# A change to a kernel

A Trainium2 kernel in raw Bass for eight cores. Each change is traced through the code before it is run; then its result is given, and at the end why.

## The inputs

From the reference program:

~~~python
D_MODEL = 1024
BATCH = 1
SEQ = 16384
DEPTH = 1
HEAD_DIM = 64
ATTN_GROUPS = ((128, 1), (512, 4), (2048, 16))
HEADS_PER_GROUP = 4
N_ATTN_HEADS = HEADS_PER_GROUP * len(ATTN_GROUPS)
ATTN_WIDTH = N_ATTN_HEADS * HEAD_DIM
ATTN_OUT_WIDTH = HEADS_PER_GROUP * HEAD_DIM
POOL_WINDOWS = (2, 4, 8, 16)
POOL_GROUP_WIDTH = D_MODEL // 16
POOL_WIDTH = POOL_GROUP_WIDTH * len(POOL_WINDOWS)
N_BRANCHES = 2
IN_WIDTH = 3 * ATTN_WIDTH + POOL_WIDTH + N_BRANCHES * D_MODEL
FFN_HIDDEN = -(-8 * D_MODEL // (3 * 256)) * 256
ROPE_THETA = 10000.0
EPS = 1e-6
NEG_INF = -1e30
kernel_name = "hybrid_dilated_attn_pool_gated_swiglu"
def setup_inputs(seed: int = 0) -> dict:
    key = jax.random.key(seed)
    ks = jax.random.split(key, 13)
    f32 = jnp.float32
    def w(k, shape, fan_in):
        return jax.random.normal(k, shape, f32) * (fan_in ** -0.5)
    def gain(k, n):
        return 1.0 + 0.1 * jax.random.normal(k, (DEPTH, n), f32)
    return {
        "x": jax.random.normal(ks[0], (BATCH, SEQ, D_MODEL), f32),
        "g_pre_mix": gain(ks[1], D_MODEL),
        "w_in": w(ks[2], (DEPTH, D_MODEL, IN_WIDTH), D_MODEL),
        "w_pool_mix": w(ks[3], (DEPTH, len(POOL_WINDOWS), POOL_GROUP_WIDTH, POOL_GROUP_WIDTH), POOL_GROUP_WIDTH),
        "pool_scale": gain(ks[4], POOL_WIDTH),
        "w_proj_attn": w(ks[5], (DEPTH, ATTN_OUT_WIDTH, D_MODEL), ATTN_OUT_WIDTH),
        "w_proj_pool": w(ks[6], (DEPTH, POOL_WIDTH, D_MODEL), POOL_WIDTH),
        "w_out": w(ks[7], (DEPTH, D_MODEL, D_MODEL), D_MODEL),
        "g_post_mix": gain(ks[8], D_MODEL),
        "g_pre_ffn": gain(ks[9], D_MODEL),
        "w_gate_up": w(ks[10], (DEPTH, D_MODEL, 2 * FFN_HIDDEN), D_MODEL),
        "w_down": w(ks[11], (DEPTH, FFN_HIDDEN, D_MODEL), FFN_HIDDEN),
        "g_post_ffn": gain(ks[12], D_MODEL),
    }
~~~

## The kernel

This version passes the check below. Parts that the changes do not touch are left out, as marked.

~~~python
import numpy as np
import concourse.bass as bass
import concourse.mybir as mybir
from concourse.bass_utils import run_bass_kernel_spmd
F32 = mybir.dt.float32
BF16 = mybir.dt.bfloat16
AF = mybir.ActivationFunctionType
ALU = mybir.AluOpType
NCORES = 8
S = 16384
D = 1024
T = S // NCORES
NT = T // 128
HT = 2048
FF = 2816
NJ = FF // 128
EPS = 1e-6
KB = 1024
DEBUG_TAPS = False
class Ev:
    __slots__ = ("sem", "val")
    def __init__(self, sem, val):
        self.sem = sem
        self.val = val
class Eng:
    def __init__(self, name):
        self.name = name
        self.ops = []
        self.meta = []
        self.sem = None
        self.count = 0
        self.seen = {}
# ... lines 33 to 46 left out
    def op(self, fn, waits=(), signal=True):
        self.wait(*waits)
        if signal:
            self.count += 1
            sem, val = self.sem, self.count
            self.meta.append(("inc", id(sem), 1))
            self.ops.append(lambda e, fn=fn, sem=sem: fn(e).then_inc(sem, 1))
            return Ev(sem, val)
        self.ops.append(lambda e, fn=fn: fn(e))
        return None
    def last(self):
        return Ev(self.sem, self.count) if self.count else None
    def dma(self, out, in_, dsem, waits=(), **kw):
        self.wait(*waits)
        dsem.count += 16
        sem = dsem.sem
        self.meta.append(("inc", id(sem), 16))
        self.ops.append(lambda e, out=out, in_=in_, sem=sem, kw=kw: e.dma_start(out=out, in_=in_, **kw).then_inc(sem, 16))
        return Ev(sem, dsem.count)
class DSem:
    def __init__(self, sem):
        self.sem = sem
        self.count = 0
class Prog:
# ... lines 71 to 83 left out
    def new_sem(self, name):
        cm = self.nc.semaphore(name)
        h = cm.__enter__()
        self._ctx.append(cm)
        return h
    def dsem(self, name):
        return DSem(self.new_sem(name))
    def sb(self, name, shape, dtype, off):
        esz = 2 if dtype == BF16 else 4
        n = 1
        for s_ in shape[1:]:
            n *= s_
        assert off % 32 == 0, (name, off)
        assert off + n * esz <= ARENA_BYTES, (name, off, n * esz)
        self.nsb += 1
        return self.nc.alloc_sbuf_tensor_at("%s_%d" % (name, self.nsb), list(shape), dtype, offset=ARENA_BASE + off)
    def barrier(self):
        evs = [e.last() for e in self.cengs]
        for e in self.engs:
            e.wait(*evs)
# ... lines 104 to 130 left out
            def _(e):
                for f in self.pe.ops:
                    f(e)
            @block.scalar
            def _(e):
                for f in self.act.ops:
                    f(e)
            @block.vector
            def _(e):
                for f in self.dve.ops:
                    f(e)
            @block.gpsimd
            def _(e):
                for f in self.pool.ops:
                    f(e)
            @block.sync
            def _(e):
                for f in self.sp.ops:
                    f(e)
        for cm in reversed(self._ctx):
            cm.__exit__(None, None, None)
ARENA_BASE = 18432
ARENA_BYTES = 229376 - ARENA_BASE
class Ring:
    def __init__(self, items):
        self.items = list(items)
        self.free = [None] * len(self.items)
        self.i = 0
    def get(self):
        k = self.i % len(self.items)
        self.i += 1
        return k, self.items[k], self.free[k]
    def release(self, k, ev):
        self.free[k] = ev
def build_program(taps=(), stop_after=None):
    nc = bass.Bass("TRN2", target_bir_lowering=False)
    def din(name, shape, dt=F32):
        return nc.dram_tensor(name, list(shape), dt, kind="ExternalInput").ap()
# ... lines 169 to 189 left out
    out_d = nc.dram_tensor("out", [T, D], F32, kind="ExternalOutput").ap()
    x1s_d = nc.dram_tensor("x1s", [T, D], F32, kind="Internal").ap()
    tap_d = {}
    for name, shape, dt in taps:
        tap_d[name] = nc.dram_tensor("tap_" + name, list(shape), dt, kind="ExternalOutput").ap()
    P = Prog(nc)
    pe, act, dve, pool, sp = P.pe, P.act, P.dve, P.pool, P.sp
    d_tap = P.dsem("d_tap")
    def tap(name, ap):
        if name not in tap_d:
            return
        P.barrier()
        nd = len(tap_d[name].shape)
        idx = tuple(slice(None) for _ in range(nd))
        evt = sp.dma(tap_d[name][idx], ap, d_tap)
        for e_ in P.engs:
            e_.wait(evt)
    def finish():
        P.barrier()
        P.run()
        pscm.__exit__(None, None, None)
        return nc
    pscm = nc.psum_tensor("ps", [128, 8, 512], F32)
# ... lines 213 to 215 left out
    def take(nbytes):
        nonlocal o
        r = o
        o += (nbytes + 63) // 64 * 64
        return r
# ... lines 221 to 236 left out
    R_HT = take(32 * KB)
    R_K = take(35328)
    R_Q = take(24 * KB)
    R_V = take(36480)
    R_W = take(24 * KB)
    R_WS = take(8 * KB)
    R_ST = take(17 * KB)
    R_ZT = take(8 * KB)
    R_YP = take(8 * KB)
    R_PT = take(4 * KB)
    R_END = o
# ... lines 248 to 252 left out
    KOFF = [1920, 1536, 0]
    qT = P.sb("qT", [128, 6, 2048], BF16, R_Q)
    R_X = R_V + 8 * KB
    v_part = [(0, 16, P.sb("vA0", [128, 16, 4, 64], BF16, R_V)), (16, 48, P.sb("vA1", [128, 32, 4, 64], BF16, R_X)),
              (48, 69, P.sb("vA2", [128, 21, 4, 64], BF16, R_X + 16512))]
    def v_blk(blk):
        for lo, hi, t in v_part:
            if lo <= blk < hi:
                return t[:, blk - lo, :, :]
# ... lines 262 to 273 left out
    def wload(group, out, in_, waits=()):
        if group not in wld_sem:
            wld_sem[group] = P.dsem("d_w_" + group)
        wld_ev[group] = pool.dma(out, in_, wld_sem[group], waits=list(waits))
    def load_wk(g):
        for c in (6 + 2 * g, 7 + 2 * g):
            wload("wk%d" % g, wqk[:, c, :, :], wk_d[c - 6])
    def load_wv(g):
        wload("wv%d" % g, wvr[:, 2 - g, :, :], wv_d[g])
    def load_wq(g):
        for c in (2 * g, 2 * g + 1):
            wload("wq%d" % g, wqk[:, c, :, :], wq_d[c])
# ... lines 286 to 289 left out
    def rstd_chain(ev_ss, col):
        if rstd_mode["act"]:
            e1 = act.op(lambda e: e.activation(out=msA[:, col:col + 1], in_=ssA[:, col:col + 1], func=AF.Sqrt, scale=1.0 / D, bias=EPS), waits=[ev_ss])
            return dve.op(lambda e: e.reciprocal(out=rsA[:, col:col + 1], in_=msA[:, col:col + 1]), waits=[e1])
        e1 = pool.op(lambda e: e.tensor_scalar(out=msA[:, col:col + 1], in0=ssA[:, col:col + 1], scalar1=1.0 / D, scalar2=EPS,
                                               op0=ALU.mult, op1=ALU.add), waits=[ev_ss])
        e2 = pool.op(lambda e: e.tensor_tensor(out=rsA[:, col:col + 1], in0=msA[:, col:col + 1], in1=nhalf[:, :], op=ALU.pow), waits=[e1])
        return e2
    NXB = 10
# ... lines 299 to 304 left out
    def sq_accum(in_ap, col, waits, jl=None, st=None):
        jl = junks if jl is None else jl
        st = junk_st if st is None else st
        k = st["i"] % 2
        st["i"] += 1
        ev = act.op(lambda e: e.activation(out=jl[k][:, :], in_=in_ap, func=AF.Square, accum_out=ssA[:, col:col + 1]),
                    waits=list(waits) + [st["ev"][k]])
        st["ev"][k] = ev
        return ev
# ... lines 314 to 318 left out
    hTc = P.sb("hTc", [128, 8, 512], BF16, R_Q + 16 * KB)
    hTd = P.sb("hTd", [128, 8, 128], BF16, R_X + 14 * KB)
    str_pe = {}
    ev_hc = {}
    NTH = HT // 128
    hTf = P.sb("hTf", [128, 8, 1024], F32, R_HT)
    xld, xcol, xss, xrs, xsc, hev = {}, {}, {}, {}, {}, {}
    def x_buf(i):
        n = i - NTH
        if n < 0:
            return i % NXB, xst[i % NXB][:, :].rearrange("p (a b) -> p a b", a=2)
        if 4 <= n < 8:
            return NXB + n - 4, hTf[:, 2 * (n - 4):2 * (n - 4) + 2, 512:1024]
        return n % 4, xst[n % 4][:, :].rearrange("p (a b) -> p a b", a=2)
    def x_load(i):
        xb, buf = x_buf(i)
        src = xh[i * 128:(i + 1) * 128, :] if i < NTH else xo[(i - NTH) * 128:(i - NTH + 1) * 128, :]
        xld[i] = sp.dma(buf, src.rearrange("p (a b) -> p a b", a=2), d_x[xb], waits=[xst_free[xb]])
    def t_sq(i):
        col = xcol[i] = ss_col[0] % 48
        ss_col[0] += 1
        jk = junk_st["i"] % 2
        junk_st["i"] += 1
        ev = act.op(lambda e: e.activation(out=junks[jk][:, :].rearrange("p (a b) -> p a b", a=2), in_=x_buf(i)[1], func=AF.Square,
                                           accum_out=ssA[:, col:col + 1]), waits=[xld[i], junk_st["ev"][jk]])
        junk_st["ev"][jk] = ev
        if i < NTH:
            xrs[i] = rstd_chain(ev, col)
        else:
            xss[i] = act.op(lambda e: e.activation(out=msA[:, col:col + 1], in_=ssA[:, col:col + 1], func=AF.Sqrt, scale=1.0 / D, bias=EPS), waits=[ev])
    def t_rc(i):
        col = xcol[i]
        xrs[i] = dve.op(lambda e: e.reciprocal(out=rsA[:, col:col + 1], in_=msA[:, col:col + 1]), waits=[xss[i]])
    def t_xs(i, on_act):
        xb, buf = x_buf(i)
        b3, col = i % 3, xcol[i]
        dst = xsb[b3][:, :].rearrange("p (a b) -> p a b", a=2)
        if on_act:
            ev = act.op(lambda e: e.activation(out=dst, in_=buf, func=AF.Copy, scale=rsA[:, col:col + 1]), waits=[xrs[i], xsb_free[b3]])
        else:
            ev = dve.op(lambda e: e.tensor_scalar(out=dst, in0=buf, scalar1=rsA[:, col:col + 1], scalar2=None, op0=ALU.mult),
                        waits=[xrs[i], xsb_free[b3]])
        xst_free[xb] = ev
        xsc[i] = ev
# ... lines 363 to 381 left out
    def t_hc(i):
        c0, c1 = i % 8 * 128, 128 * (i % 4) + 32 * (i // 4)
        ev_hc[i] = act.op(lambda e: e.activation(out=hTc[:, :, c1:c1 + 32], in_=hTs[:, :, c0 + 96:c0 + 128], func=AF.Copy), waits=[hev[i]])
    pj_ring = Ring([2, 3, 4, 5, 6, 7])
    def proj_fm(wfn, rhsfn, n, extra_waits=()):
        k_, bank, fr = pj_ring.get()
        pe.wait(fr, bank_free[bank], *extra_waits)
        ev = None
        for k in range(8):
            ev = pe.op(lambda e, k=k: e.matmul(ps[:, bank, 0:n], lhsT=wfn(k), rhs=rhsfn(k), start=(k == 0), stop=(k == 7)),
                       signal=(k == 7))
        return k_, bank, ev
    RS = R_V + 8 * KB
    cs = [P.sb("cs%d" % i, [128, 2, 512], F32, off) for i, off in enumerate((RS, RS + 4 * KB, R_V, R_V + 4 * KB))]
    qb_t = [P.sb("qb%d" % i, [128, 512], BF16, RS + 8 * KB + i * KB) for i in range(2)]
    t1_t = [P.sb("t1_%d" % i, [128, 512], F32, RS + 10 * KB + i * 2 * KB) for i in range(2)]
    assert RS + 16 * KB <= R_X + 16512
    t2_t = [P.sb("t2b_%d" % i, [128, 512], F32, R_WS + 4 * KB + i * 2 * KB) for i in range(2)]
    d_cs = [P.dsem("d_cs%d" % i) for i in range(4)]
    cs_free = [None] * 4
    cs_left = [0] * 4
    def load_tables(b, col0, nuse):
        assert cs_left[b] == 0
        cs_left[b] = nuse
        sp.dma(cs[b][:, 0, :], cos_d[:, col0:col0 + 512], d_cs[b], waits=[cs_free[b]])
        return b, sp.dma(cs[b][:, 1, :], sin_d[:, col0:col0 + 512], d_cs[b])
    DIL = (1, 4, 16)
    def q_dst(c, b):
        g = c // 2
        if g == 0:
            return qT[:, c, b * 512:(b + 1) * 512]
        n = 512 // DIL[g]
        return qT[:, c, :].rearrange("p (r L) -> p r L", r=DIL[g])[:, :, b * n:(b + 1) * n]
    def k_dst(g, pr, e0, n):
        return kT[g][:, pr, e0 - KOFF[g]:e0 - KOFF[g] + n]
# ... lines 417 to 427 left out
        def form(t):
            return t.rearrange("p (r j) -> p r j", r=16) if g == -3 else t
        def tab_ap(j):
            return cs[csb][:, j, :].rearrange("p (r j) -> p r j", r=16)[:, :, 24:32] if g == -3 else cs[csb][:, j, t0:t0 + n]
# ... lines 432 to 452 left out
    def rope_unit(chunk, src, n, g, tab, dst, waits, t0=0):
        u = rope_state["u"]
        rope_state["u"] += 1
        ub = u % 2
        k_, bank, ev = proj_fm(lambda k: wqk[:, chunk, k, :], lambda k: src[:, k, :], n, waits)
        ev_qb = act.op(lambda e: e.activation(out=qb_t[ub][:, 0:n], in_=ps[:, bank, 0:n], func=AF.Copy),
                       waits=[ev, rope_state["qb_free"][ub]])
        rope_flush()
        rope_state["pending"] = (ub, n, g, bank, k_, ev, ev_qb, tab[0], t0, tab[1], dst)
    sw_tiles = [(R_V, R_V + 4 * KB), (R_END, R_ZT + 6 * KB), (R_WS + 4 * KB, R_V + 6 * KB), (RS + 8 * KB, RS + 12 * KB)]
    t12_t = [P.sb("t12_%d" % i, [128, 2, 512], F32, o12) for i, (o12, _) in enumerate(sw_tiles)]
    t2s_t = [P.sb("t2s_%d" % i, [128, 512], F32, o2) for i, (_, o2) in enumerate(sw_tiles)]
# ... lines 465 to 508 left out
    def blk_idx(g, s_, m):
        if g == 0:
            return 48 if m == 0 else 31 + m
        if g == 1:
            return 49 + s_ if m == 0 else 16 + 4 * s_ + (m - 1)
        return 53 + s_ if m == 0 else s_
    def k_stream(q, pr):
        c0 = q % 2 * 512
        dst = kT[2][:, pr, 512 * q:512 * q + 512].rearrange("p (r L) -> p r L", r=4)
        rope_unit(10 + pr, hTs[:, :, c0:c0 + 512], 512, -1, tab_h[q], dst, [wld_ev["wk2"], [hev[t] for t in range(4 * q, 4 * q + 4)]])
        str_pe[("k", q)] = pe.last()
    def v_stream(r):
        c0 = r % 8 * 128
        v_block(wvr, 2, lambda k: hTs[:, k, c0:c0 + 128], blk_idx(2, r, 0), extra_waits=[wld_ev["wv2"], hev[r]], evac="act" if r % 4 == 0 else "dve")
        str_pe[r] = pe.last()
    def k_halo(g, pr):
        if g:
            dst = kT[1][:, pr, 0:512].rearrange("p (s L) -> p s L", s=4)
            rope_unit(8 + pr, hTc, 512, -2, tab_n, dst, [wld_ev["wk1"], ev_hc[NTH - 1]])
        else:
            rope_unit(6 + pr, hTd, 128, -3, tab_n, kT[0][:, pr, 0:128], [wld_ev["wk0"], ev_hd])
    def v_halo(g, r, evac):
        fn = (lambda k: hTc[:, k, 128 * r:128 * r + 128]) if g else (lambda k: hTd[:, k, :])
        v_block(wvr, g, fn, blk_idx(g, r, 0), extra_waits=[wld_ev["wv%d" % g], ev_hc[NTH - 1], ev_hd], evac=evac)
# ... lines 533 to 600 left out
    def u_halo(c):
        k_, bank, ev = proj_fm(lambda k: wu_t[c][:, k, :], lambda k: hTu[:, k, :], 16, [wld_ev["wu"], ev_hu])
        ev2 = dve.op(lambda e: e.tensor_copy(out=uh[:, c, :], in_=ps[:, bank, 0:16]), waits=[ev])
        pj_ring.release(k_, ev2)
        bank_free[bank] = ev2
    L = 2064
    LH = 1040
# ... lines 608 to 611 left out
    Z0 = P.sb("Z0", [128, 512], F32, R_ZT + 4 * KB)
    assert R_ST + 8256 + 8320 <= R_ZT and RS + 14 * KB + 2056 <= R_X + 16512
    zT = P.sb("zT", [128, 2, 2048], BF16, R_ZT)
    ypool = zT
    ev_X = [[], []]
    def u_unit(c, b):
        k_, bank, ev = proj_fm(lambda k: wu_t[c][:, k, :], lambda k: hT[:, k, b * 512:(b + 1) * 512], 512)
        ev2 = act.op(lambda e: e.activation(out=Xc[c][:, 16 + b * 512:16 + (b + 1) * 512], in_=ps[:, bank, 0:512], func=AF.Copy),
                     waits=[ev])
        pj_ring.release(k_, ev2)
        bank_free[bank] = ev2
        ev_X[c].append(ev2)
    ev_wz = [None, None]
    def pool_mean(c, p0, S, X, t0, n, ev):
        p1 = p0 + 64
        ev = dve.op(lambda e: e.scalar_tensor_tensor(out=zT[p0:p1, c, t0:t0 + n], in0=S, scalar=invw[p0:p1, c:c + 1],
                                                     in1=X[p0:p1, t0 + 16:t0 + 16 + n], op0=ALU.mult, op1=ALU.subtract), waits=[ev])
        if t0 == 0:
            ev = dve.op(lambda e: e.tensor_tensor(out=S[:, 0:16], in0=S[:, 0:16], in1=invc[p0:p1, c, :], op=ALU.mult), waits=[ev])
            ev = dve.op(lambda e: e.tensor_tensor(out=zT[p0:p1, c, 0:16], in0=S[:, 0:16], in1=X[p0:p1, 16:32], op=ALU.subtract), waits=[ev])
        ev_wz[c] = ev
    def window_c0(q):
        X, t0, st = Xc[0], 512 * q, {}
        def y1():
            st[0] = dve.op(lambda e: e.tensor_tensor(out=Y0[:, :], in0=X[:, t0 + 14:t0 + 528], in1=X[:, t0 + 13:t0 + 527], op=ALU.add),
                           waits=ev_X[0] + [ev_wz[0], xst_free[2:4]])
        def z1():
            st[1] = dve.op(lambda e: e.tensor_tensor(out=Z0[64:128, :], in0=Y0[64:128, 2:514], in1=Y0[64:128, 0:512], op=ALU.add), waits=[st[0]])
        return [y1, z1, lambda: pool_mean(0, 0, Y0[0:64, 2:514], X, t0, 512, st[1]), lambda: pool_mean(0, 64, Z0[64:128, :], X, t0, 512, st[1])]
    def window_c1(hh):
        X, t0, st = Xc[1], 1024 * hh, {}
        def y1():
            st[0] = dve.op(lambda e: e.tensor_tensor(out=Y1[:, 1:LH], in0=X[:, t0 + 1:t0 + LH], in1=X[:, t0:t0 + LH - 1], op=ALU.add),
                           waits=ev_X[1] + [ev_wz[0], ev_wz[1]])
        def z1():
            st[1] = dve.op(lambda e: e.tensor_tensor(out=Z1[:, 3:LH], in0=Y1[:, 3:LH], in1=Y1[:, 1:LH - 2], op=ALU.add), waits=[st[0]])
        def y2():
            st[2] = dve.op(lambda e: e.tensor_tensor(out=Y1[:, 7:LH], in0=Z1[:, 7:LH], in1=Z1[:, 3:LH - 4], op=ALU.add), waits=[st[1]])
        def z2():
            st[3] = dve.op(lambda e: e.tensor_tensor(out=Z1[64:128, 15:LH], in0=Y1[64:128, 15:LH], in1=Y1[64:128, 7:LH - 8], op=ALU.add), waits=[st[2]])
        return [y1, z1, y2, z2, lambda: pool_mean(1, 0, Y1[0:64, 16:LH], X, t0, 1024, st[3]), lambda: pool_mean(1, 64, Z1[64:128, 16:LH], X, t0, 1024, st[3])]
# ... lines 653 to 670 left out
            if b == 0 and n == 3:
                for pr in range(2):
                    k_halo(1, pr)
                    own_tick(1)
                for r in range(4):
                    v_halo(1, r, "dve")
                    if r == 1:
                        rope_flush()
                    if r % 2:
                        own_tick(1)
            if b == 0 and n == 5:
                for pr in range(2):
                    k_halo(0, pr)
                v_halo(0, 0, "dve")
                for c2 in range(2):
                    wload("wu", wu_t[c2][:, :, :], wu_d[c2])
            if b == 1 and n == 5:
                for c2 in range(2):
                    u_halo(c2)
                wload("masks", masks[:, :, :], masks_d[:, :, :])
                for g in range(4):
                    c, hf = g // 2, g % 2
                    wload("wmix", wmixb[64 * hf:64 * hf + 64, c, 64 * hf:64 * hf + 64], wmix_d[g, :, :], waits=[ev_ms4])
            if b == 1 and n == 11:
                act.wait(pe.last())
                dve.wait(pe.last(), act.last())
                for c2 in range(2):
                    ev_X[c2].append(dve.op(lambda e, c2=c2: e.tensor_copy(out=Xc[c2][:, 0:16], in_=uh[:, c2, :])))
            if b > 1 and n % 3 == 2:
                u_unit(b - 2, n // 3)
            if 0 <= 12 * (b - 2) + n - 6 < 8:
                c0_steps[12 * (b - 2) + n - 6]()
    assert own_k == [7, 15]
    ev_qk = pe.last()
    act.wait(sw_free[:2])
    ev_rope = [ev_qk, dve.last(), pool.last(), ev_const]
    def v_own(g, s_, m, evac="act"):
        if g == 0:
            cols = slice((m - 1) * 128, m * 128)
        elif g == 1:
            cols = slice(512 * (m - 1) + s_, 512 * m, 4)
        else:
            cols = slice(s_, 2048, 16)
        v_block(wvr, g, lambda k: hT[:, k, cols], blk_idx(g, s_, m), evac=evac)
    def pool_mix(c, b):
        k_, bank, fr = pj_ring.get()
        ev = pe.op(lambda e: e.matmul(ps[:, bank, 0:512], lhsT=wmixb[:, c, :], rhs=zT[:, c, b * 512:(b + 1) * 512], start=True, stop=True),
                   waits=[fr, bank_free[bank], wld_ev["wmix"], ev_wz[c]])
        ev2 = act.op(lambda e: e.activation(out=ypool[:, c, b * 512:(b + 1) * 512], in_=ps[:, bank, 0:512], func=AF.Copy,
                                            scale=pscale[:, c:c + 1]), waits=[ev])
        pj_ring.release(k_, ev2)
        bank_free[bank] = ev2
    acc = P.sb("acc", [128, 2, 2, 2048], F32, R_W)
    PT = [P.sb("PT%d" % i, [128, 2, 512], BF16, off) for i, off in enumerate((R_END, R_END + 2 * KB, R_X + 6 * KB, R_YP))]
    pt_free = [None] * 4
    def pt_slot(u):
        k = (u + 2) % 3
        return k if u < 18 or k < 2 else 3
    s_ring = Ring([(0, 1), (2, 3)])
    o_ring = Ring([4, 5])
    pj_ring = Ring([6, 7])
    dve.wait(wld_ev["masks"])
    def kcol(g, s_, slot, prev):
        m = 0 if prev else 1
        if g == 0:
            kb = 4 * s_ + slot + m
            return slice(kb * 128, (kb + 1) * 128), blk_idx(0, 0, kb)
        if g == 1:
            kb = slot + m
            return slice(512 * kb + s_, 512 * (kb + 1), 4) if kb else slice(128 * s_, 128 * (s_ + 1)), blk_idx(1, s_, kb)
        r = 4 * s_ + slot
        return slice(128 * r, 128 * (r + 1)) if prev else slice(2048 + r, 4096, 16), blk_idx(2, r, m)
    def att_scores(u):
        g, s_, half, pr = units[u]
        ks, (b0, b1), frS = s_ring.get()
        pe.wait(frS, bank_free[b0], bank_free[b1], rope_ev[2 * g + pr], rope_ev[6 + 2 * g + pr])
        for sl in range(2):
            slot = 2 * half + sl
            qs = slice((4 * s_ + slot) * 128, (4 * s_ + slot + 1) * 128)
            for prev in range(2):
                kc, _ = kcol(g, s_, slot, prev)
                col = slice((2 * prev + sl) * 128, (2 * prev + sl + 1) * 128)
                for hf in range(2):
                    ev = pe.op(lambda e, hf=hf, bank=(b0, b1)[hf], qs=qs, kc=kc, col=col: e.matmul(
                        ps[:, bank, col], lhsT=kT[g][64 * hf:64 * hf + 64, pr, kc], rhs=qT[64 * hf:64 * hf + 64, 2 * g + pr, qs], start=True, stop=True),
                        signal=(sl == 1 and prev == 1 and hf == 1))
        k3 = pt_slot(u)
        ev_e = act.op(lambda e: e.activation(out=PT[k3][:, :, :], in_=ps[:, b0:b0 + 2, :], func=AF.Exp, scale=0.125), waits=[ev, pt_free[k3]])
        s_ring.release(ks, ev_e)
        bank_free[b0] = ev_e
        bank_free[b1] = ev_e
        mv = 2 if g == 2 else ((3 if g else 1) if half == 0 and (g or s_ == 0) else 0)
        att_ev[u] = dve.op(lambda e: e.tensor_tensor(out=PT[k3][:, :, :], in0=PT[k3][:, :, :], in1=masks[:, mv, :].unsqueeze(1).to_broadcast([128, 2, 512]),
                                                     op=ALU.mult), waits=[ev_e])
    def att_apply(u):
        g, s_, half, pr = units[u]
        k3 = pt_slot(u)
        ko, bank, frO = o_ring.get()
        pe.wait(frO, bank_free[bank], att_ev[u])
        for sl in range(2):
            for prev in (1, 0):
                _, blk = kcol(g, s_, 2 * half + sl, prev)
                col = slice((2 * prev + sl) * 128, (2 * prev + sl + 1) * 128)
                for hf in range(2):
                    pe.op(lambda e, hf=hf, sl=sl, prev=prev, blk=blk, col=col: e.matmul(
                        ps[64 * hf:64 * hf + 64, bank, sl * 128:(sl + 1) * 128], lhsT=v_blk(blk)[:, 2 * pr + hf, :], rhs=PT[k3][:, hf, col],
                        start=(prev == 1), stop=(prev == 0)), signal=False)
        for prev in (1, 0):
            for hf in range(2):
                ev = pe.op(lambda e, hf=hf, prev=prev: e.matmul(
                    ps[64 * hf:64 * hf + 64, bank, 256:512], lhsT=onesb[:, :], rhs=PT[k3][:, hf, 256 * prev:256 * (prev + 1)],
                    start=(prev == 1), stop=(prev == 0)), signal=(prev == 0 and hf == 1))
        pt_free[k3] = ev
        src = ps[:, bank, :].rearrange("p (n t) -> p n t", n=2)
        if g == 0:
            t0 = s_ * 512 + half * 256
            dst = acc[:, :, pr, t0:t0 + 256]
        elif g == 1:
            dst = acc[:, :, pr, s_ + 1024 * half:1024 * (half + 1):4]
        else:
            src = ps[:, bank, :].rearrange("p (n r a) -> p n r a", n=2, r=2)
            r0 = 4 * s_ + 2 * half
            dst = acc[:, :, pr, :].rearrange("p n (a r) -> p n r a", r=16)[:, :, r0:r0 + 2, :]
        if g == 2:
            ev2 = act.op(lambda e: e.activation(out=dst, in_=src, func=AF.Copy), waits=[ev] + (ev_rope if u == 0 else []))
            acc0[0] = ev2
        else:
            ev2 = dve.op(lambda e: e.tensor_tensor(out=dst, in0=src, in1=dst, op=ALU.add), waits=[ev, acc0[0]])
            if g == 0 and half:
                acc_ev[(pr, s_)] = ev2
        o_ring.release(ko, ev2)
        bank_free[bank] = ev2
    units = [(g, s_, half, pr) for g in (2, 1, 0) for s_ in range(4) for half in range(2) for pr in range(2)]
    att_ev = {}
    acc0 = [None]
    acc_ev = {}
    oT2 = P.sb("oT2", [128, 2, 2048], BF16, R_Q + 16 * KB)
    ev_oT = {}
    norm_ev = {}
    def norm_inv(b):
        tok = slice(b * 512, (b + 1) * 512)
        ev_ln = act.op(lambda e: e.activation(out=acc[:, 1, :, tok], in_=acc[:, 1, :, tok], func=AF.Ln), waits=[acc_ev[(0, b)], acc_ev[(1, b)]])
        norm_ev[b] = act.op(lambda e: e.activation(out=acc[:, 1, :, tok], in_=acc[:, 1, :, tok], func=AF.Exp, scale=-1.0), waits=[ev_ln])
    def norm_mul(b):
        tok = slice(b * 512, (b + 1) * 512)
        ev_oT[b] = dve.op(lambda e: e.tensor_tensor(out=oT2[:, :, tok], in0=acc[:, 0, :, tok], in1=acc[:, 1, :, tok], op=ALU.mult),
                          waits=[norm_ev[b], acc_ev[(0, b)], acc_ev[(1, b)], ev_q2])
    wpa = P.sb("wpa", [128, 2, D], BF16, R_V)
    wpp = P.sb("wpp", [128, 2, D], BF16, R_V + 4 * KB)
    wgs = [P.sb("wgs%d" % i, [128, 2, 8, 128], BF16, R_ST + 8 * KB + i * 4 * KB) for i in range(2)]
    d_wm2 = P.dsem("d_wm2")
    d_wg = [P.dsem("d_wg%d" % i) for i in range(2)]
    c1_steps = dict(zip((5, 6, 7, 9, 10, 11, 13, 14, 15, 18, 21, 24), window_c1(0) + window_c1(1)))
    v_list = [(2, n, 1) for n in range(16)] + [(1, n // 4, 1 + n % 4) for n in range(16)] + [(0, 0, 1 + n) for n in range(16)]
    nv = 0
    napp = 0
    ev_gate = []
    def gate_mm():
        n = len(ev_gate)
        h, k, bank = n // 8, n % 8, 6 + n // 8
        if k == 0:
            pe.wait(bank_free[bank], wg_ev[0])
        ev_gate.append(pe.op(lambda e: e.matmul(ps[:, bank, :], lhsT=wgs[0][:, h, k, :], rhs=hT[:, k, 0:512], start=(k == 0), stop=(k == 7)), signal=(k == 7)))
    for u in range(-1, len(units) + 2):
        if u == 2:
            act.wait(*ev_rope)
        if 0 <= u < len(units):
            att_scores(u)
            if u == 15:
                ev_q2 = pe.last()
        while nv < min(len(v_list), u + 4):
            v_own(*v_list[nv], evac="dve" if u in (8, 12) else "act")
            nv += 1
        if u == 1:
            dve.wait(*ev_rope)
        if 1 <= u < 5:
            for f in c0_steps[6 + 2 * u:8 + 2 * u]:
                f()
        if 17 <= u < 21:
            pool_mix(0, u - 17)
        if u in c1_steps:
            c1_steps[u]()
        if 27 <= u < 31:
            pool_mix(1, u - 27)
            ev_yp = act.last()
        for _ in range({45: 3, 46: 3, 47: 3, 48: 4, 49: 3}.get(u, 0)):
            gate_mm()
        if napp <= u - 2:
            att_apply(napp)
            if napp == 15:
                ev_g2 = pe.last()
            napp += 1
        if u == 32:
            wg_ev = [pool.dma(wgs[i][:, :, :, :], wg_d[i], d_wg[i], waits=[ev_wz[1]]) for i in range(2)]
            pool.dma(wpa[:, :, :], wpa_d[:, :, :], d_wm2, waits=[ev_g2])
            ev_wp = pool.dma(wpp[:, :, :], wpp_d[:, :, :], d_wm2)
        if u in (38, 42, 47):
            norm_inv((u - 38) // 4)
        if u in (40, 44, 49):
            norm_mul((u - 40) // 4)
    norm_inv(3)
    norm_mul(3)
    assert nv == len(v_list) and len(ev_oT) == 4
    tap("hT", hT[:, :, :])
    tap("qT", qT[:, :, :])
    tap("acc", acc[:, :, :, :])
    tap("ypool", ypool[:, :, :])
    if stop_after == "attn":
        return finish()
    mT = P.sb("mT", [128, 8, 2048], BF16, R_K)
    sga = [P.sb("sga%d" % i, [128, 512], F32, R_V + 20 * KB + i * 2 * KB) for i in range(2)]
    sgp = [P.sb("sgp%d" % i, [128, 512], F32, R_V + 24 * KB + i * 2 * KB) for i in range(2)]
    m1 = [P.sb("m1_%d" % i, [128, 512], F32, R_ST + i * 2 * KB) for i in range(2)]
    m2 = [P.sb("m2_%d" % i, [128, 512], F32, R_ST + 4 * KB + i * 2 * KB) for i in range(2)]
    wout = P.sb("wout", [128, 8, D], BF16, R_W)
    gpost = P.sb("gpost", [128, D], F32, R_W + 16 * KB)
    wg_free = [None, None]
    d_wo = P.dsem("d_wo")
    mring = Ring([(6, 7, 0, 1), (2, 3, 4, 5)])
    sg_free = [None, None]
    m_free = [None, None]
    ev_mT = {}
    mu = 0
    for c in range(8):
        wb = c % 2
        ev_wg = wg_ev[c]
        if 1 <= c < 7:
            wg_ev.append(pool.dma(wgs[(c + 1) % 2][:, :, :, :], wg_d[c + 1], d_wg[(c + 1) % 2], waits=[wg_free[(c + 1) % 2]]))
        if c == 1:
            pool.wait(*ev_oT.values())
            for k in range(8):
                ev_wo = pool.dma(wout[:, k, :], wout_d[:, k, :], d_wo)
            ev_gp = sp.dma(gpost[:, :], gpost_d[:, :], P.dsem("d_gpost"), waits=list(ev_oT.values()))
        for b in range(4):
            ub = mu % 2
            mu += 1
            km, (b1, b2, b3, b4), frm = mring.get()
            tok = slice(b * 512, (b + 1) * 512)
            pe.wait(frm, bank_free[b1], bank_free[b2], bank_free[b3], bank_free[b4], ev_wg, ev_wp, ev_yp)
            if mu == 1:
                e1, e2 = ev_gate[7], ev_gate[15]
            else:
                for k in range(8):
                    e1 = pe.op(lambda e, k=k, wb=wb, b1=b1, tok=tok: e.matmul(ps[:, b1, :], lhsT=wgs[wb][:, 0, k, :], rhs=hT[:, k, tok], start=(k == 0), stop=(k == 7)),
                               signal=(k == 7))
                for k in range(8):
                    e2 = pe.op(lambda e, k=k, wb=wb, b2=b2, tok=tok: e.matmul(ps[:, b2, :], lhsT=wgs[wb][:, 1, k, :], rhs=hT[:, k, tok], start=(k == 0), stop=(k == 7)),
                               signal=(k == 7))
            pe.wait(ev_oT[b])
            for p_ in range(2):
                e3 = pe.op(lambda e, p_=p_, c=c, b3=b3, tok=tok: e.matmul(ps[:, b3, :], lhsT=wpa[:, p_, c * 128:(c + 1) * 128], rhs=oT2[:, p_, tok],
                                                                          start=(p_ == 0), stop=(p_ == 1)), signal=(p_ == 1))
            for j in range(2):
                e4 = pe.op(lambda e, j=j, c=c, b4=b4, tok=tok: e.matmul(ps[:, b4, :], lhsT=wpp[:, j, c * 128:(c + 1) * 128], rhs=ypool[:, j, tok],
                                                                        start=(j == 0), stop=(j == 1)), signal=(j == 1))
            if b == 3:
                wg_free[wb] = e2
            ea = act.op(lambda e, ub=ub, b1=b1: e.activation(out=sga[ub][:, :], in_=ps[:, b1, :], func=AF.Sigmoid), waits=[e1, sg_free[ub]])
            eb = act.op(lambda e, ub=ub, b2=b2: e.activation(out=sgp[ub][:, :], in_=ps[:, b2, :], func=AF.Sigmoid), waits=[e2])
            em1 = dve.op(lambda e, ub=ub, b3=b3: e.tensor_tensor(out=m1[ub][:, :], in0=ps[:, b3, :], in1=sga[ub][:, :], op=ALU.mult), waits=[ea, e3, m_free[ub]])
            em2 = dve.op(lambda e, ub=ub, b4=b4: e.tensor_tensor(out=m2[ub][:, :], in0=ps[:, b4, :], in1=sgp[ub][:, :], op=ALU.mult), waits=[eb, e4])
            sg_free[ub] = em2
            mring.release(km, em2)
            for bb in (b1, b2, b3, b4):
                bank_free[bb] = em2
            eo = pool.op(lambda e, ub=ub, c=c, tok=tok: e.tensor_tensor(out=mT[:, c, tok], in0=m1[ub][:, :], in1=m2[ub][:, :], op=ALU.add), waits=[em1, em2])
            m_free[ub] = eo
            ev_mT[b] = eo
    ev_merge = [pe.last(), pool.last()]
    tap("mT", mT[:, :, :])
    if stop_after == "merge":
        return finish()
    wdn = P.sb("wdn", [128, NJ, D], BF16, R_Q + 10 * KB)
    assert R_Q + 54 * KB <= R_W and R_K + 44 * KB <= R_Q + 10 * KB
    gfin = P.sb("gfin", [128, D], F32, R_W + 20 * KB)
    xin = [P.sb("xin%d" % i, [128, D], F32, R_ST + i * 4 * KB) for i in range(4)]
    x1b = [P.sb("x1b0", [128, D], F32, R_PT), P.sb("x1b1", [128, D], F32, R_WS), P.sb("x1b2", [128, D], F32, R_WS + 4 * KB)]
    tb = [P.sb("tb%d" % i, [128, D], F32, R_ZT + i * 4 * KB) for i in range(2)] + [P.sb("tb2", [128, D], F32, R_Q + 54 * KB)]
    assert R_Q + 58 * KB <= R_W
    xs2 = [P.sb("xs2_%d" % i, [128, D], BF16, R_YP + i * 2 * KB) for i in range(2)]
    junks2 = [P.sb("junk2_%d" % i, [128, D], BF16, R_YP + 4 * KB + i * 2 * KB) for i in range(2)]
    junk_st2 = {"i": 0, "ev": [None, None]}
    d_xi = [P.dsem("d_xi%d" % i) for i in range(4)]
    d_x1o = [P.dsem("d_x1o%d" % i) for i in range(3)]
    xin_free = [None, None, None, None]
    x1b_free = [None, None, None]
    tb_free = [None, None, None]
    xs2_free = [None, None]
    pair_ring = Ring([(2, 3), (4, 5), (6, 7)])
    tr_ring2 = Ring([0, 1])
    def pair_ap(pr_):
        return ps[:, pr_[0]:pr_[0] + 2, :].rearrange("p a b -> p (a b)")
    x1_store_ev = {}
    h2_ev = {}
    def wout_stage1(i):
        b = i % 4
        ev_x = sp.dma(xin[b][:, :], xo[i * 128:(i + 1) * 128, :], d_xi[b], waits=[xin_free[b]] + ev_merge)
        kp, pr_, frp = pair_ring.get()
        pe.wait(frp, bank_free[pr_[0]], bank_free[pr_[1]], ev_wo, ev_mT[i // 4])
        ev = None
        for hf in range(2):
            for k in range(8):
                ev = pe.op(lambda e, k=k, hf=hf, pr_=pr_: e.matmul(ps[:, pr_[0] + hf, :], lhsT=mT[:, k, i * 128:(i + 1) * 128], rhs=wout[:, k, hf * 512:(hf + 1) * 512],
                                                                  start=(k == 0), stop=(k == 7)), signal=(k == 7 and hf == 1))
        return (i, b, kp, pr_, ev, ev_x)
    def norm_part(pr_, ev_mm, col, gvec, ev_g, b):
        yap = pair_ap(pr_)
        ev_sq = sq_accum(yap, col, [ev_mm], junks2, junk_st2)
        ev_rs = rstd_chain(ev_sq, col)
        ev_t = dve.op(lambda e: e.scalar_tensor_tensor(out=tb[b][:, :], in0=yap, scalar=rsA[:, col:col + 1], in1=gvec[:, :], op0=ALU.mult, op1=ALU.mult),
                      waits=[ev_rs, tb_free[b], ev_g])
        return ev_t
    def add_part(ev_t, xres, ev_xres, outbuf, out_free, b):
        ev_o = pool.op(lambda e: e.tensor_tensor(out=outbuf[:, :], in0=tb[b][:, :], in1=xres[:, :], op=ALU.add), waits=[ev_t, ev_xres, out_free])
        tb_free[b] = ev_o
        return ev_o
    def norm_res(pr_, ev_mm, col, gvec, ev_g, xres, ev_xres, outbuf, out_free, b):
        ev_t = norm_part(pr_, ev_mm, col, gvec, ev_g, b)
        ev_o = add_part(ev_t, xres, ev_xres, outbuf, out_free, b)
        return ev_t, ev_o
    def wout_stage2a(st):
        (i, b, kp, pr_, ev_mm, ev_x) = st
        col = ss_col[0] % 48
        ss_col[0] += 1
        ev_t = norm_part(pr_, ev_mm, col, gpost, ev_gp, i % 3)
        pair_ring.release(kp, ev_t)
        bank_free[pr_[0]] = ev_t
        bank_free[pr_[1]] = ev_t
        return (i, b, ev_t, ev_x)
    def wout_stage2add(st):
        (i, b, ev_t, ev_x) = st
        xb = i % 3
        ev_o = add_part(ev_t, xin[b], ev_x, x1b[xb], x1b_free[xb], i % 3)
        xin_free[b] = ev_o
        ev_st = sp.dma(x1s_d[i * 128:(i + 1) * 128, :], x1b[xb][:, :], d_x1o[xb], waits=[ev_o])
        x1_store_ev[i] = ev_st
        return (i, xb, ev_o, ev_st)
    def wout_stage2b1(st):
        (i, b, ev_o, ev_st) = st
        col2 = ss_col[0] % 48
        ss_col[0] += 1
        ev_sq = sq_accum(x1b[b][:, :], col2, [ev_o], junks2, junk_st2)
        ev_rs = rstd_chain(ev_sq, col2)
        return (i, b, ev_st, col2, ev_rs)
    def wout_stage2b2(st):
        (i, b, ev_st, col2, ev_rs) = st
        b2 = i % 2
        ev_xs = dve.op(lambda e: e.tensor_scalar(out=xs2[b2][:, :], in0=x1b[b][:, :], scalar1=rsA[:, col2:col2 + 1], scalar2=None, op0=ALU.mult),
                       waits=[ev_rs, xs2_free[b2]])
        x1b_free[b] = [ev_xs, ev_st]
        return (i, b2, ev_xs)
    def wout_stage2tr(st):
        (i, b2, ev_xs) = st
        k_, bank, fr = tr_ring2.get()
        psb = ps[:, bank, :].bitcast(BF16).rearrange("p (k t) -> p k t", k=8)
        pe.wait(ev_xs, fr, bank_free[bank])
        ev_tr = None
        for k in range(8):
            ev_tr = pe.op(lambda e, k=k: e.transpose(out=psb[:, k, :], in_=xs2[b2][:, k * 128:(k + 1) * 128], identity=ident[:, :]), signal=(k == 7))
        xs2_free[b2] = ev_tr
        ev_ev = dve.op(lambda e: e.tensor_tensor(out=hT[:, :, i * 128:(i + 1) * 128], in0=psb, in1=gffn[:, :].unsqueeze(2).to_broadcast([128, 8, 128]), op=ALU.mult),
                       waits=[ev_tr])
        tr_ring2.release(k_, ev_ev)
        bank_free[bank] = ev_ev
        h2_ev[i] = ev_ev
    wgu_boot = [P.sb("wgub%d" % i, [128, 2, 8, 128], BF16, R_Q + i * 4 * KB) for i in range(2)]
    d_gub = [P.dsem("d_gub%d" % i) for i in range(2)]
    boot_ev = [pool.dma(wgu_boot[i][:, :, :, :], wgu_d[i], d_gub[i]) for i in range(2)]
    d_wd = P.dsem("d_wd")
    ev_gf = sp.dma(gfin[:, :], gfin_d[:, :], P.dsem("d_gfin"))
    st1, st2, st3, st4, st5 = {}, {}, {}, {}, {}
    def wout_step(it):
        if it < NT:
            st1[it] = wout_stage1(it)
        if 0 <= it - 3 < NT:
            st3[it - 3] = wout_stage2add(st2[it - 3])
        rstd_mode["act"] = it - 4 < 12
        if 0 <= it - 4 < NT:
            st4[it - 4] = wout_stage2b1(st3[it - 4])
        rstd_mode["act"] = it - 1 < 15
        if 0 <= it - 1 < NT:
            st2[it - 1] = wout_stage2a(st1[it - 1])
        rstd_mode["act"] = False
        if 0 <= it - 5 < NT:
            st5[it - 5] = wout_stage2b2(st4[it - 5])
        if 0 <= it - 6 < NT:
            wout_stage2tr(st5[it - 6])
    for it in range(NT):
        wout_step(it)
    ev_wout = pe.last()
    ffT = P.sb("ffT", [128, NJ, 1024], BF16, R_K)
    wgu = [P.sb("wgu%d" % i, [128, 2, 8, 128], BF16, R_W + i * 4 * KB) for i in range(3)]
    sa = [P.sb("sa%d" % i, [128, 512], F32, R_W + 12 * KB + i * 2 * KB) for i in range(2)]
    d_gu = [P.dsem("d_gu%d" % i) for i in range(3)]
    gu_free = [None, None, None]
    sa_free = [None, None]
    d_x1i = [P.dsem("d_x1i%d" % i) for i in range(2)]
    d_out = [P.dsem("d_out%d" % i) for i in range(2)]
    obuf = x1b
    ab_ring = Ring([(4, 5), (6, 7)])
    pair_ring2 = Ring([(0, 1), (2, 3)])
    out_evs = []
    fu = 0
    gl = 0
    loads = [(hf, j) for hf in range(2) for j in range(NJ)]
    ld_ev = {}
    def issue_gu(idx):
        hf, j = loads[idx]
        b = idx % 3
        ld_ev[idx] = pool.dma(wgu[b][:, :, :, :], wgu_d[j], d_gu[b], waits=[gu_free[b], ev_wout])
    ld_ev[0], ld_ev[1] = boot_ev
    def last_tile(pr_, evh, xres, ev_x, b):
# ... lines 1083 to 1100 left out
    def wgu_buf(idx):
        return wgu_boot[idx] if idx < 2 else wgu[idx % 3]
# ... lines 1103 to 1176 left out
def _rope_tables():
# ... lines 1178 to 1186 left out
    C = np.ascontiguousarray(cos[:, i].T)
    Sn = np.ascontiguousarray((sin[:, i] * sgn[None, :]).T)
    return C, Sn
_PROG_CACHE = {}
# ... lines 1191 to 1195 left out
    def chunks(wcols, n):
        nc_ = wcols.shape[1] // n
        return np.ascontiguousarray(wcols.reshape(8, 128, nc_, n).transpose(2, 1, 0, 3))
# ... lines 1199 to 1214 left out
    def fm(g):
        return np.ascontiguousarray(np.asarray(g, f).reshape(8, 128).T)
# ... lines 1217 to 1253 left out
        m.update(xh=np.ascontiguousarray(xh_), xo=np.ascontiguousarray(xo), masks=masks, cpk=np.concatenate([gpre, gffn, pscale, invw, invc.reshape(128, 32)], axis=1),
                 cost=np.ascontiguousarray(tab[0]), sint=np.ascontiguousarray(tab[1]))
        in_maps.append(m)
    return in_maps
def kernel(x, g_pre_mix, w_in, w_pool_mix, pool_scale, w_proj_attn, w_proj_pool, w_out,
           g_post_mix, g_pre_ffn, w_gate_up, w_down, g_post_ffn):
    in_maps = _host_inputs(x, g_pre_mix, w_in, w_pool_mix, pool_scale, w_proj_attn, w_proj_pool, w_out,
                           g_post_mix, g_pre_ffn, w_gate_up, w_down, g_post_ffn)
    nc = build_program()
    res = run_bass_kernel_spmd(nc, in_maps, core_ids=list(range(NCORES)))
    out = np.concatenate([np.asarray(r["out"], np.float32) for r in res.results], axis=0)
    return out.reshape(1, S, D)
~~~

## The check

Each version is built for the chip and then run in the instruction-level simulator with its race detector on. The run must end, and the outputs must be finite and agree with the reference within bounds. A version can fail by a data race, a semaphore race, a deadlock, NaN or inf, wrong values, a read of memory that it has not written, or a refusal by the build. The simulator fills memory that was never written with NaN and refuses most reads of bytes that still belong to an earlier tile.

## Change 1, to the kernel above

~~~diff
--- before.py
+++ after.py
@@ -868,7 +868,7 @@
             norm_inv((u - 38) // 4)
         if u in (40, 44, 49):
             norm_mul((u - 40) // 4)
-    norm_inv(3)
+    norm_ev[3] = dve.op(lambda e: e.reciprocal(out=acc[:, 1, :, 1536:2048], in_=acc[:, 1, :, 1536:2048]), waits=[acc_ev[(0, 3)], acc_ev[(1, 3)]])
     norm_mul(3)
     assert nv == len(v_list) and len(ev_oT) == 4
     tap("hT", hT[:, :, :])
@@ -878,8 +878,8 @@
     if stop_after == "attn":
         return finish()
     mT = P.sb("mT", [128, 8, 2048], BF16, R_K)
-    sga = [P.sb("sga%d" % i, [128, 512], F32, R_V + 20 * KB + i * 2 * KB) for i in range(2)]
-    sgp = [P.sb("sgp%d" % i, [128, 512], F32, R_V + 24 * KB + i * 2 * KB) for i in range(2)]
+    sga = [P.sb("sga%d" % i, [128, 512], F32, R_X + i * 2 * KB) for i in range(2)]
+    sgp = [P.sb("sgp%d" % i, [128, 512], F32, R_X + 4 * KB + i * 2 * KB) for i in range(2)]
     m1 = [P.sb("m1_%d" % i, [128, 512], F32, R_ST + i * 2 * KB) for i in range(2)]
     m2 = [P.sb("m2_%d" % i, [128, 512], F32, R_ST + 4 * KB + i * 2 * KB) for i in range(2)]
     wout = P.sb("wout", [128, 8, D], BF16, R_W)
~~~

### Trace

1. The diff.
 - Hunk 1: `norm_inv(3)` (ACT Ln, then Exp with scale -1) becomes one DVE `reciprocal` in place on `acc[:, 1, :, 1536:2048]`. Its waits are `acc_ev[(0, 3)]` and `acc_ev[(1, 3)]`, and its event goes in `norm_ev[3]`.
 - Hunk 2: `sga` moves from R_V+20..24 KB to R_X+0..4 KB, `sgp` from R_V+24..28 KB to R_X+4..8 KB. R_X is R_V+8 KB, so the pair now fills R_V+8..16 KB.

2. Operand of the reciprocal. `acc` is F32 in SBUF, [128, 2, 2, 2048]. The slice is [128, 2, 512], the same tokens that `norm_inv(3)` took with b=3 (1536 to 2048). Input and output are the same pattern, element for element, and the kernel already uses `dve.reciprocal`. exp(-ln s) equals 1/s. The denominators are sums of masked exponentials, and an empty row would have given inf in the Ln form too. Legality and values agree.

3. Do the events exist? The last units are g=0, s_=3, half=1, pr=0 and 1, at indices 46 and 47. The loop reaches u=49, where `napp <= 47` applies unit 47, so both `acc_ev[(pr, 3)]` are set. They are DVE adds, each after the ACT copies through `acc0[0]`. `norm_mul(3)` waits on `norm_ev[3]`, `acc_ev` and `ev_q2`, and writes oT2 tokens 1536..2048. The reciprocal and the multiply are neighbours on DVE. The Trainium skill's VectorE page says the drain does not protect a same-engine read after write; here the multiply names the reciprocal's event. The body of `wait` is left out, but chains such as y1 to z1 name DVE events on DVE in the same form.

4. What did the removed ACT wait order? `norm_inv(3)` held ACT until the last two DVE accumulations, hence until PE had finished `att_apply(47)`. Now ACT's next op is `ea` of mu=1, waiting only on `e1 = ev_gate[7]` and `sg_free[0] = None`; `eb` waits on `ev_gate[15]`. The gate counts are 3, 3, 3, 4, 3 at u=45..49, so gate 7 falls at u=47, before `att_apply(45)`, and gate 15 at u=49, before `att_apply(47)`. At gate 7, applies 0..44 have been issued ahead of it. PE matmuls start and complete in program order per the skill's TensorE page, so its increment covers those reads.

5. Would an early `sga` write hit a v block still to be read? At the old place, R_X+12 KB onward held vA1 blocks 40..47, g=0 blocks that units 44..47 read. That would be exposed. The new bytes R_X..R_X+8 KB are vA1 rows 0..15 at 512 B each, blocks 16..31. `blk_idx(1, s_, m)` gives 16+4*s_+(m-1), so these are the g=1 own blocks, read in units 16..31. g=0 reads 32..47 and 48, with row 16 starting at R_X+8 KB. Unit 31 is far before gate 7, so the move removes the exposure.

6. Another tenant there is `PT[2]`, R_X+6..8 KB. `pt_slot` returns 2 only for u<18 with (u+2)%3=2: u=0, 3, 15. Its last reader is `att_apply(15)`, again before gate 7. PT[3] is at R_YP.

7. Neighbours during merge: wpa is R_V..4 KB, wpp R_V+4..8 KB, ending exactly at R_X. oT2 ends at R_Q+24 KB, which is R_V. mT takes 32 KB of R_K's 35328 B. m1, m2 and wgs lie in R_ST. The placement of Xc, Y1 and Z1 is left out, but any window bytes are finished by `ev_wz[1]`, which PE waits on in `pool_mix(1)` at u=27, ahead of the gates.

8. Later tenant: wdn spans R_Q+10..54 KB, so it covers the new place (R_Q+32..40 KB) as it covered the old (R_Q+44..52 KB). Its loads are in left-out lines after the merge. The final pool add waits on `em1` and `em2`, the last readers of sga and sgp, and `ev_merge` contains `pool.last()`.

9. Does ACT running early harm PSUM or make a cycle? `ea` reads bank 6 after its gate group closes while PE fills bank 7. Applies use banks 4 and 5. PE reuses bank 6 only after `mring` release by `em2`. sga[1] waits for mu=2 matmuls, which follow PE's wait on `ev_oT[0]`. ACT depends on PE only, and DVE's reciprocal on earlier DVE adds, so no loop forms. wout's DMA into `acc` still waits on all of `ev_oT`.

10. Weighing: the riskiest access is the first `sga[0]` write, now unheld by the accumulations. It is closed by `waits=[e1, sg_free[ub]]` with e1 = `ev_gate[7]`, issued after every reader of blocks 16..31 and PT[2]. No fault was found; the forecast is a pass.

Verdict before the run: it passes the check (chance of passing: 94 in 100).

### Result

The version passed the check.

## Why change 1 passed

A near version failed with a data race:

~~~text
RaceCondition: Single-core race (core 0)
WRITE(sga0_80_122) without proper synchronization with prior op READ(vA1_19_61) which is PE instruction #2346, but this WRITE is only synchronized with PE instructions through #2344.
Prior Instruction I-2811 :  PE Matmult out=[dt.float32@ps_set+2560:[[4096, 64], [1, 128]]] in=[dt.bfloat16@PT3_73_115_set+256:[[1024, 128], [1, 128]], dt.bfloat16@vA1_19_61_set+7040:[[8192, 128], [1, 64]]] start_tensor_calc=True stop_tensor_calc=False tile_size=(128, 64) tile_position=(0, 0) 
[cut]
~~~

From that version to this one:

~~~diff
--- before.py
+++ after.py
@@ -879,6 +879,6 @@
         return finish()
     mT = P.sb("mT", [128, 8, 2048], BF16, R_K)
-    sga = [P.sb("sga%d" % i, [128, 512], F32, R_V + 20 * KB + i * 2 * KB) for i in range(2)]
-    sgp = [P.sb("sgp%d" % i, [128, 512], F32, R_V + 24 * KB + i * 2 * KB) for i in range(2)]
+    sga = [P.sb("sga%d" % i, [128, 512], F32, R_X + i * 2 * KB) for i in range(2)]
+    sgp = [P.sb("sgp%d" % i, [128, 512], F32, R_X + 4 * KB + i * 2 * KB) for i in range(2)]
     m1 = [P.sb("m1_%d" % i, [128, 512], F32, R_ST + i * 2 * KB) for i in range(2)]
     m2 = [P.sb("m2_%d" % i, [128, 512], F32, R_ST + 4 * KB + i * 2 * KB) for i in range(2)]
~~~

Replacing `norm_inv(3)` with a DVE reciprocal removes ACT's wait on the last accumulations. ACT can then write `sga[0]` as soon as `e1 = ev_gate[7]` is met. Gate 7 is issued at u=47, before `att_apply(45)`, so of the `att_apply` reads it covers those of units 0 to 44 only.

In the near version `sga[0]` stood at R_V+20 KB, which is R_X+12 to 14 KB: rows 24 to 27 of `vA1`, blocks 40 to 43. The message names a read at `vA1_19_61_set+7040`. 7040 = 27*256 + 128, so this is row 27, head 2: block 43, read with `PT3` into bank 5. That is the prev block of slot 0 in unit 45 (g=0, s_=3, half=0, pr=1), issued after gate 7. Hence "only synchronized with PE instructions through #2344", against a read at #2346.

Here `sga` and `sgp` lie at R_X to R_X+8 KB, rows 0 to 15, blocks 16 to 31. `blk_idx` gives these to g=1 own blocks, read by units 16 to 31. `PT[2]`, at R_X+6 KB, is last read by unit 15. All those reads precede gate 7 on PE, and the TensorE page says matmuls complete in program order. The deciding rule, a write ordered after every earlier reader of its bytes, comes from the message. In the original kernel the old place was protected by the `acc_ev[(0, b)], acc_ev[(1, b)]` waits in `norm_inv(3)`.

On a chip. No chip run of this version is shown, and a pass in the simulator leaves that open.

The trace in hindsight. The forecast was right. Steps 4 to 6 decided it: gate 7 precedes `att_apply(45)`, and the new bytes have no reader after unit 31. The near run confirms the exposure that step 5 saw at the old place.

Step 5 is false in "blocks 40..47, g=0 blocks that units 44..47 read": units 44 to 47 read blocks 43 to 47, while 40 to 42 are read by units 40 to 43. Within `sga[0]` only block 43 is read after gate 7.

Step 6 is false in "u=0, 3, 15": slot 2 is used at u=0, 3, 6, 9, 12 and 15.

Steps 3, 7 and 8 leaned on left-out lines: the body of `wait`, the placement of Xc, Y1 and Z1, and the wdn loads. The pass settles these for the simulator.

To carry over. When an engine's wait is removed, find the next write on that engine, take the exact event it still waits for, and list which readers of the written bytes are issued after that event. For a buffer moved along with it, the reads of its new bytes on that event's queue are covered if the last of them comes before that event and the queue completes in order; other engines' accesses to those bytes and later tenants must be checked too.
